# A change to a kernel

A Trainium2 kernel in raw Bass for eight cores. Each change is traced through the code before it is run; then its result is given, and at the end why.

## The inputs

From the reference program:

~~~python
D_MODEL = 1024
BATCH = 8
SEQ = 2048
DEPTH = 4
DEC_BATCH = 128
DEC_SEQ = 1
PAST_LEN = 16384
PAGE_SIZE = 128
CONV_WIDTH = D_MODEL // 2
CONV_HEADS = 8
CONV_K = 3
SSM_WIDTH = D_MODEL // 2
SSM_GROUP = 16
SSM_GROUPS = SSM_WIDTH // SSM_GROUP
SSM_STATE = 64
_FF_RAW = (8 * D_MODEL + 2) // 3
D_FF = ((_FF_RAW + 255) // 256) * 256
N_IN = 3 * CONV_WIDTH + SSM_WIDTH + 2 * D_MODEL
RMS_EPS = 1e-6
DT_MIN = 1e-3
DT_MAX = 1e-1
kernel_name = "gated_conv_s5_hybrid_step"
def setup_inputs(seed: int = 0) -> dict:
    key = jax.random.key(seed)
    ks = jax.random.split(key, 32)
    f32 = jnp.float32
    nrm = lambda k, s, sc: jax.random.normal(k, s, f32) * sc
    lam_im_base = jnp.pi * jnp.arange(SSM_STATE, dtype=f32)
    return {
        "x_prompt": nrm(ks[0], (BATCH, SEQ, D_MODEL), 1.0),
        "x_sample": nrm(ks[1], (DEC_BATCH, DEC_SEQ, D_MODEL), 1.0),
        "state_conv": nrm(ks[2], (DEPTH, DEC_BATCH, CONV_K - 1, CONV_WIDTH), 1.0),
        "state_ssm_re": nrm(ks[3], (DEPTH, DEC_BATCH, SSM_GROUPS, SSM_STATE), 0.5),
        "state_ssm_im": nrm(ks[4], (DEPTH, DEC_BATCH, SSM_GROUPS, SSM_STATE), 0.5),
        "norm1_g": 1.0 + nrm(ks[5], (DEPTH, D_MODEL), 0.02),
        "w_in": nrm(ks[6], (DEPTH, D_MODEL, N_IN), D_MODEL ** -0.5),
        "conv_w": nrm(ks[7], (DEPTH, CONV_K, CONV_WIDTH), CONV_K ** -0.5),
        "conv_b": nrm(ks[8], (DEPTH, CONV_WIDTH), 0.01),
        "ssm_lam_re": -0.5 + nrm(ks[9], (DEPTH, SSM_GROUPS, SSM_STATE), 0.01),
        "ssm_lam_im": lam_im_base + nrm(ks[10], (DEPTH, SSM_GROUPS, SSM_STATE), 0.01),
        "ssm_log_dt": jax.random.uniform(ks[11], (DEPTH, SSM_GROUPS), f32,
                                         math.log(DT_MIN), math.log(DT_MAX)),
        "ssm_b_re": nrm(ks[12], (DEPTH, SSM_GROUPS, SSM_STATE, SSM_GROUP), (2 * SSM_GROUP) ** -0.5),
        "ssm_b_im": nrm(ks[13], (DEPTH, SSM_GROUPS, SSM_STATE, SSM_GROUP), (2 * SSM_GROUP) ** -0.5),
        "ssm_c_re": nrm(ks[14], (DEPTH, SSM_GROUPS, SSM_GROUP, SSM_STATE), SSM_STATE ** -0.5),
        "ssm_c_im": nrm(ks[15], (DEPTH, SSM_GROUPS, SSM_GROUP, SSM_STATE), SSM_STATE ** -0.5),
        "ssm_d": nrm(ks[16], (DEPTH, SSM_WIDTH), 1.0),
        "w_glu": nrm(ks[17], (DEPTH, SSM_WIDTH, SSM_WIDTH), SSM_WIDTH ** -0.5),
        "b_glu": nrm(ks[18], (DEPTH, SSM_WIDTH), 0.01),
        "w_branch": nrm(ks[19], (DEPTH, CONV_WIDTH + SSM_WIDTH, D_MODEL), (D_MODEL // 2) ** -0.5),
        "w_out": nrm(ks[20], (DEPTH, D_MODEL, D_MODEL), (2 * DEPTH * D_MODEL) ** -0.5),
        "norm2_g": 1.0 + nrm(ks[21], (DEPTH, D_MODEL), 0.02),
        "w_gate_up": nrm(ks[22], (DEPTH, D_MODEL, 2 * D_FF), D_MODEL ** -0.5),
        "w_down": nrm(ks[23], (DEPTH, D_FF, D_MODEL), (2 * DEPTH * D_FF) ** -0.5),
        "final_g": 1.0 + nrm(ks[24], (D_MODEL,), 0.02),
    }
~~~

## The kernel

This version passes the check below. Parts that the changes do not touch are left out, as marked.

~~~python
import math
from contextlib import ExitStack
import numpy as np
import concourse.bass as bass
import concourse.mybir as mybir
from concourse.bass_utils import run_bass_kernel_spmd
F32 = mybir.dt.float32
BF16 = mybir.dt.bfloat16
ALU = mybir.AluOpType
AF = mybir.ActivationFunctionType
D = 1024
DEPTH = 4
NS = 16
# ... lines 14 to 16 left out
NCOL = 1040
# ... lines 18 to 20 left out
PTB = {"n1": 0, "n2": 32, "fg": 64, "cw": 72, "cb": 120, "bg": 136, "d": 152}
# ... lines 22 to 29 left out
def unit_table():
    u = []
    def win(tag, *c):
        u.append((tag, "w_in", 0, 8, list(c)))
    for f0 in range(2):
# ... lines 35 to 42 stand in the diff
    for j in range(8):
        if j % 2 == 0:
            u.append(("wb", "w_branch", 0, 8, [(128 * j, 256)]))
# ... lines 46 to 49 left out
    for (t0, nt) in FFN_PASSES:
# ... lines 51 to 57 left out
ULEN = [kt * sum(n for _, n in cols) for (_, _, _, kt, cols) in UNITS]
UOFF = [sum(ULEN[:i]) for i in range(NU)]
WLEN = sum(ULEN)
# ... lines 61 to 67 stand in the diff
    def mark(self, kind, *key, by=1):
        self.n[kind] = self.n.get(kind, 0) + by
        self.at[(kind,) + key] = self.n[kind]
        return self.sems[kind], by
# ... lines 72 to 74 left out
    def wait_ge(self, kind, *key):
        if self.counting:
            return
        v = self.counts.at[(kind,) + key]
        if self.seen.get(kind, 0) < v:
            self.seen[kind] = v
            self.eng.wait_ge(self.counts.sems[kind], v)
class Counting:
    def then_inc(self, sem, by):
        return self
    def wait_ge(self, sem, v):
        return self
# ... lines 87 to 92 left out
    def tensor_scalar(self, *a, **k):
        return self
# ... lines 95 to 98 left out
    def tensor_copy(self, *a, **k):
        return self
# ... lines 101 to 108 left out
    def dma_start(self, *a, **k):
        return self
def build():
    nc = bass.Bass("TRN2", target_bir_lowering=False, dynamic_dma_scratch_size=4096)
    def din(name, shape):
        return nc.dram_tensor(name, list(shape), F32, kind="ExternalInput").ap()
    def dout(name, shape):
        return nc.dram_tensor(name, list(shape), F32, kind="ExternalOutput").ap()
# ... lines 117 to 124 left out
    bch_in = din("bch", [DEPTH, 4, 32, 512])
# ... lines 126 to 132 left out
    chd = nc.dram_tensor("chd", [5, DEPTH, 4, 2, 2, 4, 64], F32, kind="Internal").ap()
    es = ExitStack()
    def sb(name, shape, dt=F32):
        return es.enter_context(nc.sbuf_tensor(name, list(shape), dt))
    X = sb("X", [128, 8, NCOL])
    H = sb("H", [128, 8, NCOL], BF16)
# ... lines 139 to 148 stand in the diff
    CAF = sb("CAF", [128, 2, 16, 9, 32], BF16)
    KF = sb("KF", [128, 16, 256], BF16)
    BXB = sb("BXB", [128, 2, 16, 32], BF16)
    PRS = sb("PRS", [128, 5, 512])
    AB = sb("AB", [128, 7, 64])
# ... lines 154 to 163 left out
    SNEW = sb("SNEW", [128, 2, 16, NS])
    SCV = sb("SCV", [128, 2, 4, NS])
    CINS = sb("CINS", [128, 4, NS])
# ... lines 167 to 175 stand in the diff
    mark = counts.mark
    state = {"counting": True}
    BANK = {}
    SLOT = {}
    UNIT_END = {}
    def bc(ap, dims, off=0):
        return bass.AP(ap.tensor, ap.offset + off, [list(ap.ap[0])] + [list(x) for x in dims])
    def pcol(name, idx):
        r = PTB[name] + idx
        return PT[:, r:r + 1]
# ... lines 186 to 189 left out
    def has_s(it):
        return it // DEPTH == SAMPLE_HALF
# ... lines 192 to 215 left out
    def tensor(e):
        W = Waits(e, counts, state["counting"])
        rel = {}
        st = {"u": 0, "banks": list(range(8)), "i": 0}
# ... lines 220 to 226 left out
        def unit(tag):
            i = st["u"]
            ui = i % NU
            assert UNITS[ui][0] == tag, (tag, UNITS[ui])
            st["u"] = i + 1
            slot = i % NSLOT
            W.wait_ge(f"w{slot}", i)
            kt = UNITS[ui][3]
            return i, RING[:, slot, 0:ULEN[ui]].rearrange("p (k c) -> p k c", k=kt), kt
# ... lines 236 to 244 left out
        def by_row(outs, n_id, b, c0, n, banks, mid=None):
# ... lines 246 to 259 left out
        def sums(n_id, b, c0, n, bk=None):
            bk = ring() if bk is None else take(bk)
            BANK["sum", n_id, b] = bk
            for kt in range(8):
                W.wait_ge("sq", n_id, b, kt)
                ins = e.matmul(PS[:, bk, 0:n], lhsT=ONESB[:], rhs=H[:, kt, c0:c0 + n], start=kt == 0, stop=kt == 7)
            ins.then_inc(*mark("sum", n_id, b))
            rel[bk] = ("rstd", n_id, b, 0)
        def kf_taps(it, r):
            bk = take(7)
            W.wait_ge("caf", it, 7, 1)
            W.wait_ge("bxb", it, 1)
            for i in range(2):
                q = 2 * r + i
                for ri in range(2):
                    for s4 in range(4):
                        ins = e.matmul(PS[32 * s4:32 * s4 + 32, bk, 256 * i + 32 * s4:256 * i + 256], lhsT=BXB[:, ri, q, :],
                                       rhs=CAF[:, ri, q, 0:8 - s4, :], start=i == 0 and ri == 0, stop=ri == 1,
                                       tile_position=(0, 32 * s4), skip_group_check=True)
            ins.then_inc(*mark("kfp", it, r))
            rel[bk] = ("kfd", it, r)
        H8 = [(k, k) for k in range(8)]
        def state_in(it, f):
# ... lines 283 to 297 left out
        def state_out(it, f):
            hb = f % 2
# ... lines 300 to 319 left out
        def sample_in(it):
            b = ring()
            BANK[it, "sb"] = b
            W.wait_ge("vs", it, 3)
            for q in range(16):
                for ri in range(2):
# ... lines 326 to 332 stand in the diff
                e.matmul(PS[:, 2, NS * q:NS * q + NS], lhsT=KF[:, q, 0:128], rhs=VS[:, q, :], start=q == 0, stop=False, skip_group_check=True)
            W.wait_ge("sstb", it)
            for q in range(16):
# ... lines 336 to 340 left out
        def conv_in(it, w, f, b, c0, n):
            W.wait_ge("h", 2 * it, b, 7)
            proj(w, 0, H, H8, c0, n, ("cin", it, f, b), it, "c", f, b)
            proj(w, 1, H, H8, c0, n, ("vcp", it, f, b), it, "v", f, b)
# ... lines 345 to 357 left out
        def mixer(it, first_sums):
            blks = blocks(it)
            nb = len(blks)
            wz = [unit("zu"), unit("zu")]
            wc = unit("cv")
            st["banks"] = [0, 1, 2, 3]
            for b, (c0, n) in enumerate(blks):
                by_row([(wz[f // 2], f % 2, (it, "u", f, b), ("ut", it, f, b)) for f in range(4)], 2 * it, b, c0, n, (4, 5, 6, 7),
                       first_sums if b == 0 else None)
                conv_in(it, wc, 0, b, c0, n)
# ... lines 368 to 387 stand in the diff
            wg = None
            for i, (j, b) in enumerate(ahead):
                if b == 0:
# ... lines 391 to 432 left out
        def ffn(it):
            blks = blocks(it)
            nb = len(blks)
            n_id = 2 * it + 1
# ... lines 437 to 440 left out
            for pi, (t0, nt) in enumerate(FFN_PASSES):
                k0 = 0
                if pi == 0:
                    ws = [unit("fgu"), unit("fgu")]
                    w2 = unit("fgu")
                    for b, (c0, n) in enumerate(blks):
# ... lines 447 to 454 stand in the diff
                    w = unit("fgu")
                    for b, (c0, n) in enumerate(blks):
                        gu(w, t, b, c0, n)
# ... lines 458 to 479 left out
        for b, (c0, n) in enumerate(blocks(0)):
# ... lines 481 to 483 left out
        for it in range(NIT):
            blks = blocks(it)
            nb = len(blks)
# ... lines 487 to 498 left out
    def scalar(e):
        W = Waits(e, counts, state["counting"])
        rel = {}
        def act(out, in_, func, **kw):
            return e.activation(out=out, in_=in_, func=func, **kw)
# ... lines 504 to 509 left out
        def norm(it, which, n_id, b, c0, n):
# ... lines 511 to 517 left out
            for kt in range(8):
# ... lines 519 to 525 left out
                act(H[:, kt, c0:c0 + n], X[:, kt, c0:c0 + n], AF.Square).then_inc(*mark("sq", n_id, b, kt))
            i = slot(b, ("fgx", it, b, 7) if which == "fg" else ("h", n_id, b, 7), "rstd", n_id, b)
            W.wait_ge("sum", n_id, b)
# ... lines 529 to 558 stand in the diff
            for s4 in range(3):
                h = slice(32 * s4, 32 * s4 + 32)
                act(KF[h, 2 * r:2 * r + 2, 32 * s4 + 32:128], PS[h, 7, :].rearrange("p (q c) -> p q c", q=2)[:, :, 32 * s4 + 32:128],
                    AF.Copy).then_inc(*mark("kfa", it, r, s4))
        def mixer(it):
            half, l = half_of(it)
            blks = blocks(it)
            nb = len(blks)
# ... lines 567 to 569 left out
            def v_copy(f, b, c0, n):
                i = slot(b, ("cin", it, f, b), it, "v", f, b)
                W.wait_ge("proj", it, "v", f, b)
                act(SCR[:, i, 0:n], PS[:, BANK[it, "v", f, b], 0:n], AF.Copy).then_inc(*mark("vcp", it, f, b))
            def taps_begin(f):
                i = 4 + 2 * (f % 2)
                slot(i, ("ya", it, f, nb - 1), it, "acc", f)
                slot(i + 1, ("ya", it, f, nb - 1), it, "acc+", f)
                acc = bass.AP(SCR[:].tensor, SCR[:, i, :].offset, [list(SCR[:].ap[0]), [1, NCOL]])
# ... lines 579 to 585 stand in the diff
                    W.wait_ge("ssm", it, f, "y", rg // 2)
                    for s4 in range(4):
                        src = PS[32 * s4:32 * s4 + 32, 2 + rg // 2, 256 * (rg % 2):256 * (rg % 2) + 256].rearrange("p (h k) -> p h k", h=2)
                        dst = bc(R[32 * rg:32 * rg + 32, YS + f, 128 * s4:128 * s4 + 1], [[512, 2], [1, 128]])
                        act(dst, src, AF.Gelu).then_inc(*mark("ys", it, f, rg, s4))
# ... lines 591 to 598 stand in the diff
                    act(at, PS[:, BANK[it, name, j, b], 0:n], AF.Sigmoid).then_inc(*mark("gate", it, j, b, g))
            for b, (c0, n) in enumerate(blks):
                for f in range(4):
# ... lines 602 to 619 stand in the diff
                if i == nb - 1:
                    gelu(2)
                    if has_s(it):
                        W.wait_ge("ssm", it, "sy")
# ... lines 624 to 637 left out
        def ffn(it):
            blks = blocks(it)
            nb = len(blks)
            st = {"k": 0, "step": 0}
            g = tables(it + 1) if it + 1 < NIT else None
            nxt = next(g) if g is not None else None
            def step():
# ... lines 645 to 649 left out
            def silu(t, b, c0, n):
                i = slot(st["k"] % 5 + 3, ("g", it, t, b), it, "silu", t, b)
                st["k"] += 1
                W.wait_ge("proj", it, "g", t, b)
                act(SCR[:, i, 0:n], PS[:, BANK[it, "g", t, b], 0:n], AF.Silu).then_inc(*mark("silu", it, t, b))
            for pi, (t0, nt) in enumerate(FFN_PASSES):
# ... lines 656 to 663 stand in the diff
                        silu(t, b, c0, n)
                        step()
# ... lines 666 to 687 left out
        for b, (c0, n) in enumerate(blocks(0)):
            norm(0, "n1", 0, b, c0, n)
        for it in range(NIT):
# ... lines 691 to 702 left out
    STEP = {}
    def vector(e):
        W = Waits(e, counts, state["counting"])
        st = {"v": 0}
        def tt(out, a, b, op):
            return e.tensor_tensor(out=out, in0=a, in1=b, op=op)
        def stt(out, a, s, b, op0, op1):
            return e.scalar_tensor_tensor(out=out, in0=a, scalar=s, in1=b, op0=op0, op1=op1)
        def own():
            st["v"] += 1
            return mark("v", st["v"])
        def done():
            W.wait_ge("v", st["v"])
        def norm(it, which, n_id, b, c0, n, kts=range(8)):
            half, l = half_of(it)
            i = SLOT["rstd", n_id, b]
            W.wait_ge("rstd", n_id, b, 1)
            name = {"n1": ("n1", l * 8), "n2": ("n2", l * 8), "fg": ("fg", 0)}[which]
            for kt in kts:
                xb = x_before(it, which, kt, b)
                if xb is not None:
                    W.wait_ge(*xb)
                dst = X if which == "fg" else H
                m = mark("fgx", it, b, kt) if which == "fg" else mark("h", n_id, b, kt)
                stt(dst[:, kt, c0:c0 + n], X[:, kt, c0:c0 + n], pcol(name[0], name[1] + kt), SCR[:, i, 0:n], ALU.mult, ALU.mult).then_inc(*m)
        def add_x(it, what, j, b, c0, n):
            W.wait_ge("proj", it, what, j, b)
            prev = {"wo": ("x", it - 1, "fd1", j, b), "fd0": ("x", it, "wo", j, b), "fd1": ("x", it, "fd0", j, b)}[what]
            if what == "wo" and it % DEPTH == 0:
                x_loaded(W, it // DEPTH, b, c0, n, j)
# ... lines 733 to 749 stand in the diff
            yield
            e.tensor_copy(TW[:, 1, :, 0:1], AB[:, 5, q0:q0 + 16].rearrange("p (q o) -> p q o", o=1)).then_inc(*own())
# ... lines 752 to 754 left out
            while n_ < 128:
# ... lines 756 to 774 left out
                tt(TW[:, 1, :, n_:2 * n_], z1, z2, ALU.add).then_inc(*(own() if n_ < 64 else mark("tw", it)))
                done()
# ... lines 777 to 847 stand in the diff
            for s4 in range(4):
                h = slice(32 * s4, 32 * s4 + 32)
                m = mark("kfd", it, r) if s4 == 3 else own()
                tt(KF[h, 2 * r:2 * r + 2, 32 * s4:32 * s4 + 32], PS[h, 7, :].rearrange("p (q c) -> p q c", q=2)[:, :, 32 * s4:32 * s4 + 32],
                   PRS[h, 3, :].rearrange("p (q c) -> p q c", q=16)[:, 2 * r:2 * r + 2, :], ALU.add).then_inc(*m)
        def mixer(it):
            half, l = half_of(it)
            blks = blocks(it)
# ... lines 856 to 898 stand in the diff
                W.wait_ge("tap", it, f)
                for b, (c0, n) in enumerate(blks):
                    W.wait_ge("proj", it, "zb", f, b)
                    tt(R[:, YA + f, c0:c0 + n], acc[:, c0:c0 + n], PS[:, BANK[it, "zb", f, b], 0:n], ALU.mult).then_inc(*mark("ya", it, f, b))
            def scan(f):
                hb = f % 2
# ... lines 905 to 923 left out
            def scan_rest(f):
                hb = f % 2
# ... lines 926 to 949 left out
                tt(HC[:, l, 0, qs], o1(v1[:, 0]), o1(v2[:, 0]), ALU.subtract).then_inc(*own())
                tt(HC[:, l, 1, qs], o1(v1[:, 1]), o1(v2[:, 1]), ALU.add).then_inc(*mark("scan", it, f, "end"))
            def sample_ssm():
                ar = bc(AB[:, 0, 16 * l:16 * l + 16], [[1, 16], [0, NS]])
                ai = bc(AB[:, 1, 16 * l:16 * l + 16], [[1, 16], [0, NS]])
                t1 = PRS[:, 0, 0:256].rearrange("p (q t) -> p q t", t=NS)
# ... lines 956 to 977 stand in the diff
                        e.tensor_copy(V[32 * s4:32 * s4 + 32].rearrange("p (f r) h k -> p r f h k", f=4)[:, rg, :, hs],
                                      R[32 * rg:32 * rg + 32, UT:UT + 4, 128 * c:128 * c + 128]).then_inc(*mark("vu", it, c, rg))
                if c0 + n > 1024:
                    for rg in range(4):
                        e.tensor_copy(VS[96:128].rearrange("p (f r) t -> p r f t", f=4)[:, rg],
                                      R[32 * rg:32 * rg + 32, UT:UT + 4, 1024:1024 + NS]).then_inc(*mark("vs", it, rg))
            def merge(j, b, c0, n):
# ... lines 985 to 991 left out
                tt(R[:, MT[j], c0:c0 + n], ga, gs, ALU.add).then_inc(*mark("m", it, j, b))
            if it:
                W.wait_ge("tap", it - 1, 3)
            for b, (c0, n) in enumerate(blks):
# ... lines 996 to 1016 stand in the diff
            for b, (c0, n) in enumerate(blks):
                for mo in range(4):
# ... lines 1019 to 1026 left out
        def tail(it, what, which, n_it, n_id):
            blks = blocks(it)
            nb = len(blks)
            for b, (c0, n) in enumerate(blks):
# ... lines 1031 to 1035 left out
                else:
                    pc0, pn = blks[b - 1]
                    norm(n_it, which, n_id, b - 1, pc0, pn, range(0, 2))
                    add_x(it, what, TAILJ[2], b, c0, n)
# ... lines 1040 to 1046 stand in the diff
            st["step"] = 0
            g = tables(it + 1) if it + 1 < NIT else None
            def step():
# ... lines 1050 to 1053 left out
            def glu(t, t0, b, c0, n):
                i = SLOT[it, "silu", t, b]
                W.wait_ge("silu", it, t, b)
                W.wait_ge("proj", it, "up", t, b)
                tt(R[:, t - t0, c0:c0 + n], SCR[:, i, 0:n], PS[:, BANK[it, "up", t, b], 0:n], ALU.mult).then_inc(*mark("g", it, t, b))
            for pi, (t0, nt) in enumerate(FFN_PASSES):
# ... lines 1060 to 1067 stand in the diff
                        glu(t, t0, b, c0, n)
                        step()
                if pi == 1 and g is not None:
# ... lines 1071 to 1079 left out
        def parameters():
# ... lines 1081 to 1147 left out
            e.tensor_copy(TP[:, 0:8, :], PS[0:64, 5:7, :].rearrange("p b (z c) -> p (b z) c", z=4)).then_inc(*own())
            e.tensor_copy(TP[:, 8:10, :], PS[0:64, 7, 0:256].rearrange("p (z c) -> p z c", z=2)).then_inc(*mark("pv", "tp"))
        W.wait_ge("msk")
# ... lines 1151 to 1159 stand in the diff
            for j in range(4):
                if j % 2 == 0:
                    for b, (c0, n) in enumerate(blks):
# ... lines 1163 to 1174 left out
        W = Waits(e, counts, state["counting"])
# ... lines 1176 to 1196 left out
    def sync(e):
        W = Waits(e, counts, state["counting"])
# ... lines 1199 to 1204 left out
        def prep_loads(it):
            l = it % DEPTH
            stb = GS[:, 0].rearrange("p q (z x) -> p (q z) x", z=2).rearrange("p (z q) x -> p z (q x)", z=2)
            stc = GS[:, 1].rearrange("p q (z x) -> p (q z) x", z=2).rearrange("p (z q) x -> p z (q x)", z=2)
            if it:
# ... lines 1210 to 1230 stand in the diff
            l = it % DEPTH
            if l:
                W.wait_ge("snew", it - 1)
                W.wait_ge("sstb", it - 1)
                W.wait_ge("tap", it - 1, 3)
# ... lines 1236 to 1248 left out
        for b, (c0, n) in enumerate(blocks(0)):
            load_x(0, b, c0, n)
        W.wait_ge("pv", "tp")
        for z in range(10):
            m, ri = z // 2, z % 2
# ... lines 1254 to 1257 left out
        for it in range(NIT):
# ... lines 1259 to 1288 left out
    for _ in range(2):
# ... lines 1290 to 1303 left out
def kernel(**inp):
# ... lines 1305 to 1320 left out
    pt = f(np.concatenate([rows(inp["norm1_g"], 32), rows(inp["norm2_g"], 32), rows(inp["final_g"], 8), rows(inp["conv_w"], 48),
# ... lines 1322 to 1324 left out
    lam = f(np.stack([state(inp["ssm_lam_re"]), state(inp["ssm_lam_im"]), ldt], 0).transpose(3, 4, 0, 1, 2).reshape(128, 3, 64))
    bb = np.stack([f(inp["ssm_b_re"]), f(inp["ssm_b_im"])], 1).reshape(DEPTH, 2, 4, 4, 2, 64, 16)
    bst = f(bb.transpose(0, 4, 5, 1, 2, 3, 6).reshape(DEPTH, 128, 2, 256))
    bch = f(bb.transpose(0, 2, 4, 6, 1, 3, 5).reshape(DEPTH, 4, 32, 512))
    cc = np.stack([f(inp["ssm_c_re"]), f(inp["ssm_c_im"])], 1).reshape(DEPTH, 2, 16, 2, 16, 64)
    cst = f(cc.transpose(0, 3, 5, 1, 2, 4).reshape(DEPTH, 128, 2, 256))
# ... lines 1331 to 1359 left out
~~~

## The check

Each version is built for the chip and then run in the instruction-level simulator with its race detector on. The run must end, and the outputs must be finite and agree with the reference within bounds. A version can fail by a data race, a semaphore race, a deadlock, NaN or inf, wrong values, a read of memory that it has not written, or a refusal by the build. The simulator fills memory that was never written with NaN and refuses most reads of bytes that still belong to an earlier tile.

## Change 1, to the kernel above

~~~diff
--- before.py
+++ after.py
@@ -35,8 +35,8 @@
         win("zu", (1536 + 256 * f0, 256))
     for f in range(4):
         win("cv", (512 + 128 * f, 128), (1024 + 128 * f, 128))
-        if f % 2 == 0:
-            win("zb", (128 * f, 256))
+        if f % 2:
+            win("zb", (128 * f - 128, 256))
     for j in range(3):
         win("gg", (2048 + 128 * j, 128), (3072 + 128 * j, 128))
     u.append(("glu", "w_glu", 0, 4, [(0, 512)]))
@@ -61,7 +61,7 @@
 KINDS = ("proj", "ssm", "sum", "kfp", "par",
          "ut", "vcp", "acc", "ys", "gate", "sig", "silu", "sq", "rstd", "wbf", "bxb", "caf", "kfa", "sstb", "pex",
          "v", "cin", "tap", "ya", "h", "x", "utg", "m", "g", "hbf", "scan", "tw", "cm", "kfd", "fgx", "snew", "pv",
-         "msk", "vu", "vs", "dd")
+         "msk", "vu", "vs", "dd", "snc")
 class Counts:
     def __init__(self, sems):
         self.sems, self.at, self.n = sems, {}, {}
@@ -139,10 +139,11 @@
     R = sb("R", [128, 16, NCOL], BF16)
     RING = sb("RING", [128, NSLOT, 2048], BF16)
     SCR = sb("SCR", [128, NSCR, 520])
-    CIN = sb("CIN", [128, 256 + NCOL])
+    CIN0 = sb("CIN", [128, 256 + NCOL])
     TW = sb("TW", [128, 2, 16, 128])
     GS = sb("GS", [128, 2, 4, 128])
-    HBF = sb("HBF", [128, 2, 2, 4, 129], BF16)
+    HB2 = sb("HBF", [128, 2, 1032], BF16)
+    HBF = HB2[:].rearrange("p h (r q k) -> p h r q k", r=2, q=4)
     V = sb("V", [128, 16, 2, 128], BF16)
     VS = sb("VS", [128, 16, NS], BF16)
     WBF = sb("WBF", [128, 2, 2, 16, 128], BF16)
@@ -167,9 +168,16 @@
     PS = es.enter_context(nc.psum_tensor("ps", [128, 8, 512], F32))
     CH = R[:, 0:2, :].rearrange("p a b -> p (a b)").bitcast(F32)[:, 0:640].rearrange("p (z c) -> p z c", z=10)
     TP = R[0:64, 12:16, :].rearrange("p a b -> p (a b)").bitcast(F32)[:, 0:1280].rearrange("p (z c) -> p z c", z=10)
+    CIN1 = R[:, 12:16, :].rearrange("p a b -> p (a b)").bitcast(F32)[:, 0:256 + NCOL]
+    CINB = (CIN0[:], CIN1)
+    VF = V[:].rearrange("p q h k -> p (q h k)").bitcast(F32).rearrange("p (f x) -> p f x", f=4)
+    HF = [HB2[:, hb, :].bitcast(F32)[:, 0:512] for hb in range(2)]
+    PW = (CIN0[:, 0:512], CIN0[:, 512:1024], PRS[:, 1, :], PRS[:, 2, :])
+    PA = (HF[0], HF[1], PRS[:, 0, :], HF[0])
     dma_kinds = ([f"w{i}" for i in range(NSLOT)] + [f"lx{b}{k}" for b in range(3) for k in range(2)]
-                 + ["lxs", "lam", "pt", "bst", "cst", "pbt", "pw", "pa4", "sst", "scv",
-                    "chd", "yst", "ystb", "scs0", "scs1", "ssn", "out"])
+                 + ["lxs", "lam", "pt", "bst", "cst", "sst", "scv",
+                    "chd", "yst", "ystb", "scs0", "scs1", "ssn", "out"]
+                 + [f"{k}{f}" for k in ("pbt", "pw", "pa4") for f in range(4)])
     sems = {k: es.enter_context(nc.semaphore(f"s_{k}")) for k in KINDS}
     sems.update({k: es.enter_context(nc.semaphore(f"d_{k}")) for k in dma_kinds})
     counts = Counts(sems)
@@ -326,7 +334,7 @@
                     ins = e.matmul(PS[:, b, 256 * ri + NS * q:256 * ri + NS * q + NS], lhsT=WBF[:, 1, ri, q, :], rhs=VS[:, q, :],
                                    start=q == 0 and ri == 0, stop=True, skip_group_check=True)
             ins.then_inc(*mark("ssm", it, "sb"))
-            rel[b] = ("snew", it)
+            rel[b] = ("snc", it)
         def sample_out(it):
             take(2)
             for q in range(16):
@@ -368,20 +376,27 @@
             st["banks"] = [4, 5, 6, 7]
             wb_ = None
             for f in range(4):
+                if f < 3:
+                    wc = unit("cv")
+                    for b, (c0, n) in enumerate(blks):
+                        conv_in(it, wc, f + 1, b, c0, n)
+                if it:
+                    state_in(it, f)
                 if f % 2 == 0:
                     wb_ = unit("zb")
                 for b, (c0, n) in enumerate(blks):
                     proj(wb_, f % 2, H, H8, c0, n, ("ya", it, f, b), it, "zb", f, b)
-                if f < 3:
-                    wc = unit("cv")
-                    for b, (c0, n) in enumerate(blks):
-                        conv_in(it, wc, f + 1, b, c0, n)
-                if it == 0 and f == 0:
-                    for r in range(8):
-                        kf_taps(0, r)
-                state_in(it, f)
-                if f == 1 or f == 2:
+                if it and (f == 1 or f == 2):
                     state_out(it, f - 1)
+            if it == 0:
+                for r in range(8):
+                    kf_taps(0, r)
+                state_in(0, 0)
+                state_in(0, 1)
+                state_out(0, 0)
+                state_in(0, 2)
+                state_out(0, 1)
+                state_in(0, 3)
             if has_s(it):
                 sample_in(it)
             ahead = [(j, b) for j in range(3) for b in range(nb)][:6 if nb == 2 else 7]
@@ -447,8 +462,9 @@
                         outs = []
                         for t in range(2):
                             outs += [(ws[t], 0, (it, "g", t, b), ("silu", it, t, b)), (ws[t], 1, (it, "up", t, b), ("g", it, t, b))]
-                        by_row(outs, n_id, b, c0, n, [0, 1, 2, 3] if b % 2 == 0 else [4, 5, 6, 0],
-                               (lambda: sums(n_id, nb - 1, *blks[nb - 1], 6)) if b == 0 else None)
+                        by_row(outs, n_id, b, c0, n, [0, 1, 2, 3] if b % 2 == 0 else [4, 5, 6, 7],
+                               (lambda: sums(n_id, nb - 1, *blks[nb - 1], 7)) if b == 0 else None)
+                    for b, (c0, n) in enumerate(blks):
                         gu(w2, 2, b, c0, n)
                     k0 = 3
                 for t in range(t0 + k0, t0 + nt):
@@ -529,30 +545,39 @@
             act(SCR[:, i, 0:n], PS[:, BANK["sum", n_id, b], 0:n], AF.Ln, bias=EPSC[:, 0:1], scale=1.0 / D).then_inc(*mark("rstd", n_id, b, 0))
             W.wait_ge("rstd", n_id, b, 0)
             act(SCR[:, i, 0:n], SCR[:, i, 0:n], AF.Exp, scale=-0.5).then_inc(*mark("rstd", n_id, b, 1))
-        def tables(it):
-            w = [PRS[:, 1, :].rearrange("p (z x) -> p z x", z=2), PRS[:, 2, :].rearrange("p (z x) -> p z x", z=2)]
-            stc = GS[:, 1].rearrange("p q (z x) -> p (q z) x", z=2).rearrange("p (z q) x -> p z (q x)", z=2)
-            def v4(t):
-                return t.rearrange("p z (q c) -> p z q c", q=16)
+        PQ = [PRS[:, z, :].rearrange("p (z q c) -> p z q c", z=2, q=16) for z in range(5)]
+        STC = GS[:, 1].rearrange("p q (z x) -> p (q z) x", z=2).rearrange("p (z q) x -> p z (q x)", z=2).rearrange("p z (q c) -> p z q c", q=16)
+        def inputs(it):
             for f in range(4):
                 for hs in (1, 0):
                     for g2 in range(2):
                         yield ("cm", it, "w", f, hs)
                         W.wait_ge("cm", it, "w", f, hs)
-                        act(WBF[:, hs, :, 4 * f:4 * f + 4, 64 * g2:64 * g2 + 64], w[1 - hs].rearrange("p z (q x) -> p z q x", q=4), AF.Copy,
+                        src = VF[:, f, :] if hs else PW[f]
+                        act(WBF[:, hs, :, 4 * f:4 * f + 4, 64 * g2:64 * g2 + 64], src.rearrange("p (z q x) -> p z q x", z=2, q=4), AF.Copy,
                             scale=MG2[:, g2:g2 + 1]).then_inc(*mark("wbf", it, f, hs, g2))
+        def outputs_begin(it):
             for g2 in range(2):
                 h = slice(64 * g2, 64 * g2 + 64)
                 yield ("cm", it, "bx")
                 W.wait_ge("cm", it, "bx")
-                act(BXB[h, :, :, 16 * g2:16 * g2 + 16], v4(w[0])[h], AF.Copy).then_inc(*mark("bxb", it, g2))
-            for m in range(9):
-                src = stc if m == 0 else w[m % 2]
+                act(BXB[h, :, :, 16 * g2:16 * g2 + 16], PQ[1][h], AF.Copy).then_inc(*mark("bxb", it, g2))
+            yield from outputs(it, 0, 0)
+        def outputs(it, m0, m1):
+            for m in range(m0, m1 + 1):
+                src = STC if m == 0 else PQ[1 + m % 2]
                 for g2 in range(2):
                     h = slice(64 * g2, 64 * g2 + 64)
                     yield ("cm", it, "c", m)
                     W.wait_ge("cm", it, "c", m)
-                    act(CAF[h, :, :, m, 16 * g2:16 * g2 + 16], v4(src)[h], AF.Copy).then_inc(*mark("caf", it, m, g2))
+                    act(CAF[h, :, :, m, 16 * g2:16 * g2 + 16], src[h], AF.Copy).then_inc(*mark("caf", it, m, g2))
+        def tables(it):
+            yield from inputs(it)
+            yield from outputs_begin(it)
+            yield from outputs(it, 1, 8)
+        def run(g):
+            for _ in g:
+                pass
         def kf_taps(it, r):
             W.wait_ge("kfp", it, r)
             act(KF[:, 2 * r:2 * r + 2, 128:256], PS[:, 7, :].rearrange("p (q c) -> p q c", q=2)[:, :, 128:256], AF.Copy).then_inc(*mark("kfa", it, r, 3))
@@ -579,7 +604,7 @@
                 ncol = 1040 if has_s(it) else 1024
                 for b in range(nb):
                     W.wait_ge("cin", it, f, b)
-                act(acc[:, 0:ncol], CIN[:, 256:256 + ncol], AF.Identity, scale=pcol("cw", l * 12 + 8 + f),
+                act(acc[:, 0:ncol], CINB[f % 2][:, 256:256 + ncol], AF.Identity, scale=pcol("cw", l * 12 + 8 + f),
                     bias=pcol("cb", l * 4 + f)).then_inc(*mark("acc", it, f))
             def gelu(f):
                 for rg in range(4):
@@ -591,8 +616,6 @@
             def gate(j, b, c0, n):
                 if j == 0:
                     W.wait_ge("ssm", it, 3, "b")
-                    if has_s(it):
-                        W.wait_ge("ssm", it, "sb")
                 for (name, (kind, i, at), g) in zip(("ga", "gs"), gate_at(it, j, b, n), range(2)):
                     slot((kind, i) if kind == "wbg" else i, ("m", it, j, b), it, name, j, b)
                     W.wait_ge("proj", it, name, j, b)
@@ -602,18 +625,27 @@
                     W.wait_ge("proj", it, "u", f, b)
                     act(R[:, UT + f, c0:c0 + n], PS[:, BANK[it, "u", f, b], 0:n], AF.Copy).then_inc(*mark("ut", it, f, b))
                 v_copy(0, b, c0, n)
+            if it == 0:
+                run(inputs(0))
             for f in range(4):
                 taps_begin(f)
                 if f < 3:
                     for b, (c0, n) in enumerate(blks):
                         v_copy(f + 1, b, c0, n)
-                if it == 0 and f == 0:
-                    for _ in tables(0):
-                        pass
-                    for r in range(8):
-                        kf_taps(0, r)
-                if f == 1 or f == 2:
+                if it == 0:
+                    run(outputs_begin(0) if f == 0 else outputs(0, 2 * f - 1, 2 * f if f < 3 else 8))
+                elif f == 1 or f == 2:
                     gelu(f - 1)
+            if it == 0:
+                for r in range(8):
+                    kf_taps(0, r)
+                gelu(0)
+                gelu(1)
+            if has_s(it):
+                W.wait_ge("ssm", it, "sb")
+                if l:
+                    W.wait_ge("ssn", it - 1)
+                act(SNEW[:].rearrange("p r q t -> p (r q t)"), PS[:, BANK[it, "sb"], :], AF.Copy).then_inc(*mark("snc", it))
             ahead = [(j, b) for j in range(3) for b in range(nb)][:6 if nb == 2 else 7]
             for i, (j, b) in enumerate(ahead):
                 gate(j, b, *blks[b])
@@ -656,8 +688,10 @@
                 k0 = 0
                 if pi == 0:
                     for b, (c0, n) in enumerate(blks):
-                        for t in range(3):
+                        for t in range(2):
                             silu(t, b, c0, n)
+                    for b, (c0, n) in enumerate(blks):
+                        silu(2, b, c0, n)
                     k0 = 3
                 for t in range(t0 + k0, t0 + nt):
                     for b, (c0, n) in enumerate(blks):
@@ -733,17 +767,10 @@
             else:
                 W.wait_ge(*prev)
             tt(X[:, j, c0:c0 + n], X[:, j, c0:c0 + n], PS[:, BANK[it, what, j, b], 0:n], ALU.add).then_inc(*mark("x", it, what, j, b))
-        def tables(it):
-            l = it % DEPTH
-            q0 = 16 * l
-            ach = PRS[:, 0, :].rearrange("p (z x) -> p z x", z=2)
-            w = [PRS[:, 1, :].rearrange("p (z x) -> p z x", z=2), PRS[:, 2, :].rearrange("p (z x) -> p z x", z=2)]
-            P = PRS[:, 3, :].rearrange("p (z x) -> p z x", z=2)
-            Q = PRS[:, 4, :].rearrange("p (z x) -> p z x", z=2)
-            stb = GS[:, 0].rearrange("p q (z x) -> p (q z) x", z=2).rearrange("p (z q) x -> p z (q x)", z=2)
-            stc = GS[:, 1].rearrange("p q (z x) -> p (q z) x", z=2).rearrange("p (z q) x -> p z (q x)", z=2)
-            def swap(t):
-                return bass.AP(t.tensor, t.offset + 256, [list(t.ap[0]), [-256, 2], [1, 256]])
+        PQ = [PRS[:, z, :].rearrange("p (z x) -> p z x", z=2) for z in range(5)]
+        STB, STC = (GS[:, z].rearrange("p q (z x) -> p (q z) x", z=2).rearrange("p (z q) x -> p z (q x)", z=2) for z in range(2))
+        def turns(it):
+            q0 = 16 * (it % DEPTH)
             if it:
                 W.wait_ge("scan", it - 1, 3, "end")
             e.tensor_copy(TW[:, 0, :, 0:1], AB[:, 4, q0:q0 + 16].rearrange("p (q o) -> p q o", o=1)).then_inc(*own())
@@ -777,71 +804,79 @@
                 if n_ == 64:
                     W.wait_ge("tw", it)
                 n_ *= 2
-            def cmul(out, s, mr, mi, *name):
-                yield
-                tt(P, s, mr, ALU.mult).then_inc(*own())
-                yield
-                tt(Q, swap(s), mi, ALU.mult).then_inc(*own())
-                yield
-                done()
-                tt(out[:, 0, :], P[:, 0, :], Q[:, 0, :], ALU.subtract).then_inc(*own())
-                yield
-                tt(out[:, 1, :], P[:, 1, :], Q[:, 1, :], ALU.add).then_inc(*mark("cm", it, *name))
-                STEP["cm", it, *name] = st["step"]
-                W.wait_ge("cm", it, *name)
             yield
-            wr = bc(w[1], [[0, 2], [1, 256]])
-            wi = bc(w[1], [[0, 2], [1, 256]], 256)
-            ar = bc(ach, [[0, 2], [1, 256]])
-            ai = bc(ach, [[0, 2], [1, 256]], 256)
+        def cmul(it, out, s, mr, mi, *name):
+            P, Q = PQ[3], PQ[4]
+            yield
+            tt(P, s, mr, ALU.mult).then_inc(*own())
+            yield
+            tt(Q, bass.AP(s.tensor, s.offset + 256, [list(s.ap[0]), [-256, 2], [1, 256]]), mi, ALU.mult).then_inc(*own())
+            yield
+            done()
+            tt(out[:, 0, :], P[:, 0, :], Q[:, 0, :], ALU.subtract).then_inc(*own())
+            yield
+            tt(out[:, 1, :], P[:, 1, :], Q[:, 1, :], ALU.add).then_inc(*mark("cm", it, *name))
+            STEP["cm", it, *name] = st["step"]
+            W.wait_ge("cm", it, *name)
+        def inputs(it):
             for f in range(4):
-                for k in ("pbt", "pw", "pa4"):
-                    W.wait_ge(k, it, f)
-                yield from cmul(w[0], w[0], wr, wi, "w", f, 1)
-                yield from cmul(w[1], w[0], ar, ai, "w", f, 0)
+                pb, pw = (t.rearrange("p (z x) -> p z x", z=2) for t in (VF[:, f, :], PW[f]))
+                W.wait_ge(f"pbt{f}", it)
+                W.wait_ge(f"pw{f}", it)
+                yield from cmul(it, pb, pb, bc(PW[f], [[0, 2], [1, 256]]), bc(PW[f], [[0, 2], [1, 256]], 256), "w", f, 1)
+                W.wait_ge(f"pa4{f}", it)
+                yield from cmul(it, pw, pb, bc(PA[f], [[0, 2], [1, 256]]), bc(PA[f], [[0, 2], [1, 256]], 256), "w", f, 0)
+        def v4(t):
+            return t.rearrange("p z (q c) -> p z q c", q=16)
+        def cmul_s(it, out, s, zr, zi, conj, *name):
+            P, Q = PQ[3], PQ[4]
+            q0 = 16 * (it % DEPTH)
             def cmr(z):
                 return bc(AB[:, z, q0:q0 + 16], [[0, 2], [1, 16], [0, 16]])
-            def v4(t):
-                return t.rearrange("p z (q c) -> p z q c", q=16)
-            def cmul_s(out, s, zr, zi, conj, *name):
-                yield
-                tt(v4(P), v4(s), cmr(zr), ALU.mult).then_inc(*own())
-                yield
-                sw = bass.AP(s.tensor, s.offset + 256, [list(s.ap[0]), [-256, 2], [16, 16], [1, 16]])
-                tt(v4(Q), sw, cmr(zi), ALU.mult).then_inc(*own())
-                yield
-                done()
-                tt(out[:, 0, :], P[:, 0, :], Q[:, 0, :], ALU.add if conj else ALU.subtract).then_inc(*own())
-                yield
-                tt(out[:, 1, :], P[:, 1, :], Q[:, 1, :], ALU.subtract if conj else ALU.add).then_inc(*mark("cm", it, *name))
-                STEP["cm", it, *name] = st["step"]
-                W.wait_ge("cm", it, *name)
+            yield
+            tt(v4(P), v4(s), cmr(zr), ALU.mult).then_inc(*own())
+            yield
+            sw = bass.AP(s.tensor, s.offset + 256, [list(s.ap[0]), [-256, 2], [16, 16], [1, 16]])
+            tt(v4(Q), sw, cmr(zi), ALU.mult).then_inc(*own())
+            yield
+            done()
+            tt(out[:, 0, :], P[:, 0, :], Q[:, 0, :], ALU.add if conj else ALU.subtract).then_inc(*own())
+            yield
+            tt(out[:, 1, :], P[:, 1, :], Q[:, 1, :], ALU.subtract if conj else ALU.add).then_inc(*mark("cm", it, *name))
+            STEP["cm", it, *name] = st["step"]
+            W.wait_ge("cm", it, *name)
+        def outputs_begin(it):
             W.wait_ge("bst", it)
-            W.wait_ge("wbf", it, 3, 1, 1)
-            yield from cmul_s(w[0], stb, 2, 3, False, "bx")
+            W.wait_ge("wbf", it, 2, 0, 1)
+            yield from cmul_s(it, PQ[1], STB, 2, 3, False, "bx")
             yield
             W.wait_ge("cst", it)
-            e.tensor_scalar(out=stc[:, 1, :], in0=stc[:, 1, :], scalar1=-1.0, scalar2=None, op0=ALU.mult, op1=ALU.bypass).then_inc(*mark("cm", it, "c", 0))
+            e.tensor_scalar(out=STC[:, 1, :], in0=STC[:, 1, :], scalar1=-1.0, scalar2=None, op0=ALU.mult, op1=ALU.bypass).then_inc(*mark("cm", it, "c", 0))
             STEP["cm", it, "c", 0] = st["step"]
             W.wait_ge("cm", it, "c", 0)
-            s = stc
             W.wait_ge("wbf", it, 3, 0, 1)
-            for m in range(8):
-                if m == 0:
-                    o = w[1]
-                else:
-                    if m == 1:
-                        W.wait_ge("bxb", it, 1)
-                    else:
-                        W.wait_ge("caf", it, m - 1, 1)
-                    o = w[0] if s is w[1] else w[1]
-                yield from cmul_s(o, s, 0, 1, True, "c", m + 1)
-                s = o
+        def outputs(it, m0, m1):
+            for m in range(m0, m1 + 1):
+                if m == 2:
+                    W.wait_ge("bxb", it, 1)
+                if m > 2:
+                    W.wait_ge("caf", it, m - 2, 1)
+                yield from cmul_s(it, PQ[1 + m % 2], STC if m == 1 else PQ[1 + (m - 1) % 2], 0, 1, True, "c", m)
+        def skips(it):
             yield
             done()
-            r0 = PTB["d"] + q0
+            r0 = PTB["d"] + 16 * (it % DEPTH)
             tt(PRS[:, 3, :].rearrange("p (q c) -> p q c", q=16), bc(ID32[:, 0:1], [[0, 16], [1, 32]]), bc(PT[:, r0:r0 + 1], [[1, 16], [0, 32]]),
                ALU.mult).then_inc(*mark("dd", it))
+        def tables(it):
+            yield from turns(it)
+            yield from inputs(it)
+            yield from outputs_begin(it)
+            yield from outputs(it, 1, 8)
+            yield from skips(it)
+        def run(g):
+            for _ in g:
+                pass
         def kf_skip(it, r):
             W.wait_ge("dd", it)
             W.wait_ge("kfa", it, r, 2)
@@ -856,43 +891,40 @@
             nb = len(blks)
             sample = has_s(it)
             def cin(f):
-                if f:
-                    W.wait_ge("tap", it, f - 1)
-                elif it:
-                    W.wait_ge("tap", it - 1, 3)
                 for b, (c0, n) in enumerate(blks):
                     cin1(f, b, c0, n)
             def cin1(f, b, c0, n):
                 W.wait_ge("proj", it, "c", f, b)
                 W.wait_ge("vcp", it, f, b)
-                if f:
-                    W.wait_ge("acc", it, f - 1)
-                elif it:
-                    W.wait_ge("acc", it - 1, 3)
-                tt(CIN[:, 256 + c0:256 + c0 + n], PS[:, BANK[it, "c", f, b], 0:n], SCR[:, SLOT[it, "v", f, b], 0:n], ALU.mult).then_inc(*mark("cin", it, f, b))
+                if f > 1 or it:
+                    before = (it, f - 2) if f > 1 else (it - 1, f + 2)
+                    W.wait_ge("acc", *before)
+                    W.wait_ge("tap", *before)
+                tt(CINB[f % 2][:, 256 + c0:256 + c0 + n], PS[:, BANK[it, "c", f, b], 0:n], SCR[:, SLOT[it, "v", f, b], 0:n], ALU.mult).then_inc(*mark("cin", it, f, b))
             def taps(f):
+                CB = CINB[f % 2]
                 w0, w1 = pcol("cw", l * 12 + f), pcol("cw", l * 12 + 4 + f)
                 acc = bass.AP(SCR[:].tensor, SCR[:, SLOT[it, "acc", f], :].offset, [list(SCR[:].ap[0]), [1, NCOL]])
                 def row(a):
-                    return CIN[:, 128 * a:128 * a + 256].rearrange("p (r k) -> p r k", r=2)
+                    return CB[:, 128 * a:128 * a + 256].rearrange("p (r k) -> p r k", r=2)
                 W.wait_ge("cin", it, f, nb - 1)
                 e.tensor_copy(row(0)[:, :, 1:128], row(8)[:, :, 0:127]).then_inc(*own())
                 e.tensor_copy(row(0)[:, :, 0:1], CONVST[:, l, :, f:f + 1]).then_inc(*own())
                 done()
                 e.tensor_copy(CONVST[:, l, :, f:f + 1], row(8)[:, :, 127:128]).then_inc(*own())
                 W.wait_ge("acc", it, f)
-                stt(acc[:, 0:1024], CIN[:, 128:1152], w1, acc[:, 0:1024], ALU.mult, ALU.add).then_inc(*own())
+                stt(acc[:, 0:1024], CB[:, 128:1152], w1, acc[:, 0:1024], ALU.mult, ALU.add).then_inc(*own())
                 done()
                 if sample:
                     sa = acc[:, 1024:1040]
                     if f == 0 and it % DEPTH:
                         W.wait_ge("scs1", it - 1)
-                    e.tensor_copy(CINS[:, f, :], CIN[:, 1280:1296]).then_inc(*mark("tap", it, f, "s"))
+                    e.tensor_copy(CINS[:, f, :], CB[:, 1280:1296]).then_inc(*mark("tap", it, f, "s"))
                     W.wait_ge("scv", l)
                     stt(sa, SCV[:, 1, f, :], w1, sa, ALU.mult, ALU.add).then_inc(*own())
                     done()
                     stt(sa, SCV[:, 0, f, :], w0, sa, ALU.mult, ALU.add).then_inc(*own())
-                stt(acc[:, 0:1024], CIN[:, 0:1024], w0, acc[:, 0:1024], ALU.mult, ALU.add).then_inc(*mark("tap", it, f))
+                stt(acc[:, 0:1024], CB[:, 0:1024], w0, acc[:, 0:1024], ALU.mult, ALU.add).then_inc(*mark("tap", it, f))
             def ya(f):
                 acc = bass.AP(SCR[:].tensor, SCR[:, SLOT[it, "acc", f], :].offset, [list(SCR[:].ap[0]), [1, NCOL]])
                 done()
@@ -956,22 +988,21 @@
                 t2 = PRS[:, 0, 256:512].rearrange("p (q t) -> p q t", t=NS)
                 W.wait_ge("sst", l)
                 W.wait_ge("scan", it, 3, "end")
-                if l:
-                    W.wait_ge("ssn", it - 1)
+                W.wait_ge("snc", it)
                 for ri in range(2):
                     tt(t1, SST[:, ri], ar, ALU.mult).then_inc(*own())
                     tt(t2, SST[:, 1 - ri], ai, ALU.mult).then_inc(*own())
                     done()
-                    tt(SNEW[:, ri], t1, t2, ALU.subtract if ri == 0 else ALU.add).then_inc(*own())
+                    tt(SNEW[:, ri], SNEW[:, ri], t1, ALU.add).then_inc(*own())
                     done()
-                W.wait_ge("ssm", it, "sb")
-                for ri in range(2):
-                    tt(SNEW[:, ri], SNEW[:, ri], PS[:, BANK[it, "sb"], 256 * ri:256 * ri + 256].rearrange("p (q t) -> p q t", t=NS),
-                       ALU.add).then_inc(*(mark("snew", it) if ri else own()))
+                    tt(SNEW[:, ri], SNEW[:, ri], t2, ALU.subtract if ri == 0 else ALU.add).then_inc(*(mark("snew", it) if ri else own()))
+                    if ri == 0:
+                        done()
             def spread(b, c0, n):
                 W.wait_ge("ut", it, 3, b)
                 if it and b == 0:
                     W.wait_ge("ssm", it - 1, 3, "y", 1)
+                W.wait_ge("wbf", it, 3, 1, 1)
                 for c in range(c0 // 128, min(c0 + n, 1024) // 128):
                     hs, s4 = c // 4, c % 4
                     for rg in range(4):
@@ -996,21 +1027,26 @@
                 spread(b, c0, n)
                 cin1(0, b, c0, n)
             taps(0)
-            ya(0)
             cin(1)
             if it == 0:
-                st["step"] = 0
-                for _ in tables(0):
-                    pass
+                for f in range(4):
+                    ya(f)
+                    run(outputs_begin(0) if f == 0 else outputs(0, 2 * f - 1, 2 * f if f < 3 else 8))
+                    if f < 3:
+                        taps(f + 1)
+                    if f < 2:
+                        cin(f + 2)
+                run(skips(0))
                 for r in range(8):
                     kf_skip(0, r)
             for f in range(4):
                 scan(f)
-                if f < 3:
-                    taps(f + 1)
-                    ya(f + 1)
+                if it:
+                    ya(f)
+                    if f < 3:
+                        taps(f + 1)
                 scan_rest(f)
-                if f < 2:
+                if it and f < 2:
                     cin(f + 2)
             if sample:
                 sample_ssm()
@@ -1040,7 +1076,8 @@
                     norm(n_it, which, n_id, b - 1, pc0, pn, range(2, 4))
                     add_x(it, what, TAILJ[3], b, c0, n)
                     norm(n_it, which, n_id, b - 1, pc0, pn, range(4, 8))
-            norm(n_it, which, n_id, nb - 1, *blks[nb - 1])
+            if which != "n2":
+                norm(n_it, which, n_id, nb - 1, *blks[nb - 1])
         def ffn(it):
             blks = blocks(it)
             nb = len(blks)
@@ -1060,8 +1097,12 @@
                 k0 = 0
                 if pi == 0:
                     for b, (c0, n) in enumerate(blks):
-                        for t in range(3):
+                        if b == nb - 2:
+                            norm(it, "n2", 2 * it + 1, nb - 1, *blks[nb - 1])
+                        for t in range(2):
                             glu(t, t0, b, c0, n)
+                    for b, (c0, n) in enumerate(blks):
+                        glu(2, t0, b, c0, n)
                     k0 = 3
                 for t in range(t0 + k0, t0 + nt):
                     for b, (c0, n) in enumerate(blks):
@@ -1151,9 +1192,12 @@
         e.tensor_reduce(out=MG2[:], in_=IDF[:].rearrange("p (r g c) -> p g r c", r=4, g=2), axis=mybir.AxisListType.XY, op=ALU.add).then_inc(*own())
         e.tensor_reduce(out=ID32[:], in_=IDF[:].rearrange("p (r c) -> p c r", r=4), axis=mybir.AxisListType.X, op=ALU.add).then_inc(*own())
         parameters()
+        st["step"] = 0
+        run(turns(0))
         W.wait_ge("pt")
         for b, (c0, n) in enumerate(blocks(0)):
             norm(0, "n1", 0, b, c0, n)
+        run(inputs(0))
         for it in range(NIT):
             blks = blocks(it)
             mixer(it)
@@ -1210,21 +1254,22 @@
                 W.wait_ge("scan", it - 1, 3, "end")
             e.dma_start(out=stb, in_=bst_in[l]).then_inc(*mark("bst", it, by=16))
             e.dma_start(out=stc, in_=c_in[l]).then_inc(*mark("cst", it, by=16))
-            W.wait_ge("tw", it)
-            if it == 0:
+            if it:
+                W.wait_ge("ssm", it - 1, 3, "y", 1)
+                W.wait_ge("tap", it - 1, 3)
+            else:
                 W.wait_ge("chd", 0)
             for f in range(4):
-                if f:
-                    W.wait_ge("wbf", it, f - 1, 1, 1)
-                    W.wait_ge("cm", it, "w", f - 1, 0)
-                e.dma_start(out=PRS[:, 1, :], in_=bc4(bch_in, l * 65536 + f * 16384, [[0, 4], [512, 32], [1, 512]])).then_inc(*mark("pbt", it, f, by=16))
+                if f == 2:
+                    W.wait_ge("tw", it)
                 o = l * 4096 + f * 1024
+                e.dma_start(out=VF[:, f, :], in_=bc4(bch_in, l * 65536 + f * 16384, [[0, 4], [512, 32], [1, 512]])).then_inc(*mark(f"pbt{f}", it, by=16))
                 for s4 in range(4):
-                    e.dma_start(out=PRS[32 * s4:32 * s4 + 32, 0, :], in_=bc4(chd, 4 * 16384 + o, [[512, 2], [0, 16], [1, 512]])).then_inc(*mark("pa4", it, f, by=16))
-                if f:
-                    W.wait_ge("wbf", it, f - 1, 0, 1)
+                    e.dma_start(out=PW[f][32 * s4:32 * s4 + 32], in_=bc4(chd, (3 - s4) * 16384 + o, [[512, 2], [0, 16], [1, 512]])).then_inc(*mark(f"pw{f}", it, by=16))
+                if f == 3:
+                    W.wait_ge("cm", it, "w", 0, 0)
                 for s4 in range(4):
-                    e.dma_start(out=PRS[32 * s4:32 * s4 + 32, 2, :], in_=bc4(chd, (3 - s4) * 16384 + o, [[512, 2], [0, 16], [1, 512]])).then_inc(*mark("pw", it, f, by=16))
+                    e.dma_start(out=PA[f][32 * s4:32 * s4 + 32], in_=bc4(chd, 4 * 16384 + o, [[512, 2], [0, 16], [1, 512]])).then_inc(*mark(f"pa4{f}", it, by=16))
         def bc4(t, off, dims):
             return bass.AP(t.tensor, t.offset + off, [list(x) for x in dims])
         def sample_in(it):
~~~

### Trace

**1. Hunks, in order.**
- `unit_table`: order becomes cv0, cv1, zb(0), cv2, cv3, zb(256).
- `KINDS`: adds `snc`.
- Buffers: `CIN` becomes `CIN0` plus `CIN1` over R rows 12 to 15. `VF` views V as fp32, `HF` views HB2 as fp32. `PW` and `PA` are staging lists. There are twelve per-f DMA semaphores.
- Tensor: `snc` releases the sample bank, the mixer order changes, and the FFN uses bank 7 with w2 done last.
- Scalar: tables are split, it 0 is interleaved, and an `snc` copy is added.
- Vector: the same split, alternating `CINB`, a new `sample_ssm`, a wait in `spread`, and the last n2 norm moved into `ffn`.
- Sync: staging loads go to VF, PW and PA.

**2. Units.** The mixer calls cv (before the loop). At f=0 it calls cv, then zb; at f=1, cv; at f=2, cv, then zb; at f=3, none. That is cv0, cv1, zb, cv2, cv3, zb, equal to the table. Columns are `128 * f - 128` = 0 and 256. The `assert` holds.

**3. Views.** HB2 has 1032 bf16 per half, hence 516 fp32, of which 512 are used. V has 16·2·128 = 4096 bf16 = 2048 fp32 = 4×512. CIN1 takes 1296 of 2080 fp32. `bc` and the swap build `bass.AP` from `.tensor` of a bitcast view. The dtype is part of the tensor handle, so the view must carry an fp32 handle, with offset 256 counted in fp32. No new SBUF is allocated. Semaphores grow by 1+12−3 = 10, and the printed names stay below the 256 on the core, of which some are reserved.

**4. Are VF, PW and PA loaded over live data?** For it>0 sync waits `ssm it-1, 3, "y", 1` and `tap it-1, 3`. Matmuls complete in program order, as the Trainium skill's TensorE page says, so the V, HBF and WBF reads of the earlier layer are done. `tap 3` follows taps(2) on the vector engine, and taps(2) waited `acc 2`, so CIN0 is free. PRS rows 0 to 2 are loaded from f=2 on, after `tw`, which follows sample_ssm and kf_skip on the vector queue. kf_skip waited `kfa`, which scalar issues after its last CAF copy. PA[3] reuses HF[0] after `cm w 0 0`, when both products of f=0 have been read.

**5. Are the staged values overwritten too early?** `spread` waits `wbf it 3 1 1`, the last scalar read of VF. PW[0] and PW[1] reads come earlier on the same counter, and `cin1(0)` follows `spread`, so CIN0 is safe. For PRS: bx writes row 1 after `wbf 2 0 1`; m=1 writes row 2 after `wbf 3 0 1`; m=2 writes row 1 after `bxb 1`; m=3 writes row 2 after `caf 1`; m=8 writes row 1 after `caf 6`. Scalar reads `PQ[1 + m % 2]`, the same rows. Each DMA counter is waited at its full count: 16 for pbt, 64 for pw, and 64 for pa4.

**6. Does CIN1 collide in R?** The constants UT, YA, YS and MT are left out. TP occupied the same rows 12 to 15 at the start. Its DMA reads feed `chd`; sync waits `chd`, then issues pw, and vector waits pw before the mixer. Earlier PE reads of R precede `proj c 1`. Merges into R come after taps(3) on the same engine, and ya(3), between them, waits `tap it 3`. A collision with YS, which gelu(0) writes, cannot be shown or excluded from the print.

**7. CIN reuse.** For f=2, `before` = (it,0); for f=3, (it,1); for f=0 and 1 of a later layer, (it−1,2) and (it−1,3). Both `acc` and `tap` are waited. This is the right pair for two alternating buffers.

**8. Could it 0 deadlock in the first block loop?** Vector's `spread(0)` now waits `wbf 0 3 1 1`, which scalar issues only after its whole loop over blocks. PE uses ring banks 0 to 3, two per block in `conv_in`. With nb=2 it needs four banks and never waits for `cin`, so scalar reaches `run(inputs(0))`. With nb=3 the third block needs bank 0, released by `cin 0 0 0`, which stands behind the wait: a cycle. So the value of nb at it 0 decides. `SAMPLE_HALF` and `blocks` are left out. Guards inside sample-only code are written `if l` and `it % DEPTH` rather than `if it`, which points towards the sample in the second half and nb=2 at it 0, but does not prove it.

**9. Rest of it 0, nb=2.** Vector: ya0, bx and c0, taps1, cin2; ya1, c1–2, taps2, cin3; ya2, c3–4, taps3; ya3, c5–8. Scalar: acc0, v1, bx and c0; acc1, v2, c1–2; acc2, v3, c3–4; acc3, c5–8. acc2 needs ya0 and cin2, both earlier on vector. Vector's m=3 needs `caf 1`, behind v2, whose matmul needs banks freed by cin1, vcp1 and ya0. taps(3) needs acc3, behind c3–4, which vector issues before it. No cycle appears. kf_taps then waits `caf 7`, and kf_skip follows `skips`.

**10. Later layers.** PE issues conv1, state_in0, zb0, conv2, state_in1, zb1, state_out0. Vector does cin1, scan0, ya0, taps1, cin2, scan1. With nb=3, conv2's third block waits `cin 2` of block 0; vector reaches that after taps(1) and scan_rest(0), and neither visibly needs a later PE instruction. scan_rest's body is left out. gelu(0) follows v_copy(2), so zb1 and state_out0 can issue.

**11. Sample state.** The copy is 512 columns to 2·16·16 elements in the same order. Scalar waits `sb` and, when `l`, `ssn`. Vector waits `snc`, adds t1, then subtracts or adds t2 with `done()` between. The wait on `sb` removed from `gate` is still made by scalar earlier in the same function.

**12. FFN.** All three engines do t=0,1 per block, then t=2 for every block. The last norm runs at b = nb−2, before PE needs its H: b=0 for nb=2, b=1 for nb=3. `sums` takes bank 7, `rel[7]` waits `rstd`, and the next row takes 7 after it. That `rstd` depends on the sum issued in row b=0, not on the moved norm, so it closes. kf_taps later takes 7 through `rel`.

**13. Weighing.** No printed line yields a certain fault. The first possible one is the hang of step 8, if it 0 has three blocks; the second is row overlap of CIN1. The riskiest new access is staging over V, closed by `W.wait_ge("wbf", it, 3, 1, 1)` and the `ssm` wait in sync. The forecast is that this version passes.

Verdict before the run: it passes the check (chance of passing: 71 in 100).

### Result

The version passed the check.

## Why change 1 passed

A near version failed with a data race:

~~~text
RaceCondition: Single-core race (core 0)
WRITE(V) without proper synchronization with prior op READ(V) which is Activation instruction #39, but this WRITE is only synchronized with Activation instructions through #31.
Prior Instruction I-25353 : ACT Activation out=[dt.bfloat16@WBF_set+4160:[[8192, 128], [2048, 2], [128, 4], [1, 64]]] in=[dt.float32@V_set:[[2048, 128], [1, 512]], 0, dt.float32@MG2_set+1:[[2, 128], [1, 1]], 0] func=ActivationFunctionType.Copy  update:S[s_wbf]++1
Current Instruction I-30592 : DVE TensorCopy out=[dt.bfloat16@V_set:[[4096, 32], [1024, 4], [1, 128]]] in=[dt.bfloat16@R_set+8320:[[16640, 32], [1040, 4], [1, 128]]]  update:S[s_vu]++1
~~~

From that version to this one:

~~~diff
--- before.py
+++ after.py
@@ -1003,4 +1003,5 @@
                 if it and b == 0:
                     W.wait_ge("ssm", it - 1, 3, "y", 1)
+                W.wait_ge("wbf", it, 3, 1, 1)
                 for c in range(c0 // 128, min(c0 + n, 1024) // 128):
                     hs, s4 = c // 4, c % 4
~~~

The riskiest new access is staging the input weights in V. `VF` makes V hold four fp32 tables of 512, and scalar's `act(WBF[:, hs, ...` reads `VF[:, f, :]` when hs is 1. `spread` then writes bf16 over the same bytes on the vector engine.

In the first layer vector runs `run(inputs(0))` before the mixer. That waits for its own `cm` marks, never for scalar's copies. Its next wait on `wbf` is in `outputs_begin`, after `spread`.

The near version's message names this pair. WBF offset 4160 is 4096 + 64, so the read is hs=1, f=0, g2=1. The write is `spread`'s first copy: c=0, rg=0, with R row 8320/1040 = 8. Vector was ordered only through ACT #31, likely the `ut` copy of f=3, block 0.

The sole differing line, `W.wait_ge("wbf", it, 3, 1, 1)`, closes it: scalar's `wbf` marks follow its loop order, so (3, 1, 1) covers every VF read. Later layers already had this order, since `tables(it + 1)` waits `wbf` (3, 0, 1) during the preceding `ffn`. The rule, that engines are ordered only by semaphores, is the Trainium skill's architecture page's; the message shows it enforced.

On a chip. No chip run of this version is shown, and a pass in the simulator leaves that open.

The trace in hindsight. Step 5 decided it: it named `wbf it 3 1 1` as the last scalar read of VF, placed before `spread`'s writes.

Step 8 left the block count at layer 0 open, and its hint from `if l` was a guess. The near message likely settles it: after `ut` f=3 of block 0 come one v copy, four `ut`, one v copy and two `wbf`, which makes 8, and 39 − 31 = 8. Three blocks would give 13. So nb is 2, and the pass shows no hang.

Step 6, whether `CIN1` overlaps live R rows, rested on left-out constants. Step 10 rested on the left-out body of `scan_rest`, and step 3 on how bitcast views carry their type. The pass clears all three for the simulator.

To carry over. When a buffer is reused as staging that a second engine reads, check that the engine rewriting it waits for that engine's last read, especially in the first layer, where work that normally sits between the read and the rewrite may be reordered.
